# A change to a kernel

A Trainium2 kernel in raw Bass. Each change is traced through the code before it is run; then its result is given, and at the end why.

## The inputs

From the reference program:

~~~python
D_MODEL = 1024
BATCH = 1
SEQ = 1024
DEPTH = 2
DEC_BATCH = 8
DEC_SEQ = 8
PAST_LEN = 512
PAGE_SIZE = 128
N_META = 16
N_EVEN = (DEPTH + 1) // 2
N_ODD = DEPTH // 2
CONV_A_CH = D_MODEL // 2
CONV_A_WIDTH = 31
N_HEADS_B = 8
HEAD_DIM_B = (D_MODEL // 2) // N_HEADS_B
ATT_B_CH = N_HEADS_B * HEAD_DIM_B
Q_BLOCK = 128
FORGET_BIAS_INIT = 3.0
SCONV_CH = D_MODEL // 2
SCONV_WIDTH = 3
POOL_CH = D_MODEL // 2
POOL_WINDOWS = (2, 4, 8, 16)
N_POOL_GROUPS = len(POOL_WINDOWS)
POOL_GROUP_CH = POOL_CH // N_POOL_GROUPS
POOL_HIST = max(POOL_WINDOWS) - 1
D_FF = ((8 * D_MODEL // 3 + 255) // 256) * 256
EVEN_IN = 2 * CONV_A_CH + 3 * ATT_B_CH + N_HEADS_B
EVEN_MIX = CONV_A_CH + ATT_B_CH
ODD_IN = 3 * SCONV_CH + POOL_CH
ODD_MIX = SCONV_CH + POOL_CH
DEEPNORM_ALPHA = float((2 * DEPTH) ** 0.25)
DEEPNORM_BETA = float((8 * DEPTH) ** -0.25)
LN_EPS = 1e-5
kernel_name = "hybrid_conformer_fox_shortconv_pool_step"
~~~

The reference program's inputs, by name, type and shape:

~~~text
x_prompt: float32 [1, 1024, 1024]
x_sample: float32 [8, 8, 1024]
cache_k: float32 [40, 1, 128, 8, 64]
cache_v: float32 [40, 1, 128, 8, 64]
cache_logf: float32 [40, 1, 128, 8]
page_table: int32 [8, 4]
state_conv_a: float32 [8, 1, 30, 512]
state_sconv: float32 [8, 1, 2, 512]
state_pool: float32 [8, 1, 15, 512]
meta_tokens: float32 [16, 1024]
w_in_even: float32 [1, 1024, 2568]
b_forget: float32 [1, 8]
w_dw_a: float32 [1, 31, 512]
b_dw_a: float32 [1, 512]
ln_a_g: float32 [1, 512]
ln_a_b: float32 [1, 512]
w_out_even: float32 [1, 1024, 1024]
w_in_odd: float32 [1, 1024, 2048]
w_sconv: float32 [1, 3, 512]
w_pool_mix: float32 [1, 4, 128, 128]
pool_scale: float32 [1, 512]
w_out_odd: float32 [1, 1024, 1024]
ln_mix_g: float32 [2, 1024]
ln_mix_b: float32 [2, 1024]
w_ffn_gate: float32 [2, 1024, 2816]
w_ffn_up: float32 [2, 1024, 2816]
w_ffn_down: float32 [2, 2816, 1024]
ln_ffn_g: float32 [2, 1024]
ln_ffn_b: float32 [2, 1024]
~~~

## The kernel

This version passes the check below. Parts that the changes do not touch are left out, as marked.

~~~python
from contextlib import ExitStack
import numpy as np
import concourse.bass as bass
from concourse import mybir
F32 = mybir.dt.float32
F32R = mybir.dt.float32r
I32 = mybir.dt.int32
ALU = mybir.AluOpType
ACT = mybir.ActivationFunctionType
AX_X = mybir.AxisListType.X
P = 128
D = 1024
KT = D // P
META, SEQ = 16, 1024
TP = META + SEQ
NS, NQ = 8, 8
T = TP + NS * NQ
NC = 3
C = T // NC
HALF = D // 2
HT = HALF // P
NH, HD = 8, 64
CW, SW, PW = 31, 3, 16
HA, HS, HP = CW - 1, SW - 1, PW - 1
# ... lines 25 to 32 left out
NTT = (T + P - 1) // P
EA, ES, EP = HA + TP + NS * (HA + NQ), HS + TP + NS * (HS + NQ), HP + TP + NS * (HP + NQ)
R_DW, R_BDW, R_LAG, R_LAB, R_SC, R_PS = 0, 31, 32, 33, 34, 37
R_MG, R_MB, R_FG, R_FB, R_ALL = 38, 42, 46, 50, 54
# ... lines 37 to 48 left out
TU_X, TU_PAR, TU_SA, TU_A, TU_KV, TU_LF, TU_LFS, TU_ST, TU_Y = 0, 18, 19, 21, 23, 41, 42, 43, 45
# ... lines 50 to 74 left out
def build(nc, t):
    ctx = ExitStack()
    with ctx:
# ... lines 78 to 81 left out
        def sem(name):
            return ctx.enter_context(nc.semaphore(name))
        CST, o = at("CST", 16512, [P, K_SEL])
        PRT, o = at("PRT", o, [P, HT, R_ALL])
# ... lines 86 to 91 left out
        AH, o = at("AH", A0, [P, KT, T], F32R)
        AL, B0 = at("AL", o, [P, KT, T], F32R)
        R0 = B0 + 12 * T * 4
        QKV, _ = at("QKV", B0, [P, 12, T])
        AEXT, o = at("AEXT", R0, [P, HT, EA])
        CACC, _ = at("CACC", o, [P, T])
        STA, o = at("STA", B0 + 11 * T * 4, [HA, HALF])
        STB, _ = at("STB", o, [NS * NQ, HALF])
        S, o = at("S", R0 + 26400, [P, 2, C])
        HF, _ = at("HF", o, [P, 2, C])
        ACMP, _ = at("ACMP", o, [P, HT, NS, NQ])
        SELC, _ = at("SELC", o, [P, NS, NH, NQ])
# ... lines 104 to 107 left out
        HH, o = at("HH", B0, [P, 2, T], F32R)
        HL, o = at("HL", o, [P, 2, T], F32R)
        Y, o = at("Y", o, [P, KT, T])
# ... lines 111 to 114 left out
        YCA, o = at("YCA", B0 + 8 * T * 4, [P, HT, C])
# ... lines 116 to 121 left out
        PIN, o = at("PIN", o, [R_ALL, HALF])
        SIN, o = at("SIN", o, [P, 2, HALF])
        STG, o = at("STG", A0, [P, 4, HALF])
        LFZ, o = at("LFZ", o, [NH, 3, T])
        LFC, o = at("LFC", o, [NH, TP])
        LCH, o = at("LCH", o, [NH, TP], F32R)
        LCL, o = at("LCL", o, [NH, TP], F32R)
        LFO, o = at("LFO", o, [P, NTT, NH])
# ... lines 130 to 135 left out
        VP, o = at("VP", o, [P, 2, NTT, P])
        PT, o = at("PT", o, [P, 2, NTT, P])
        KS2, o = at("KS2", o, [96, 2, TP], F32R)
        QBA, o = at("QBA", o, [32, TP])
# ... lines 140 to 155 left out
        MIX, o = at("MIX", B0, [P, HT, ES + T + EP])
        YEXT, BG, PEXT = MIX[:, :, 0:ES], MIX[:, :, ES:ES + T], MIX[:, :, ES + T:]
        assert (ES + T + EP) * 4 <= 4 * T * 4
        T1, o = at("T1", o, [P, EP + 1])
        T2, o = at("T2", o, [P, EP + 1])
        DH, o = at("DH", o, [P, T], F32R)
        WMR, _ = at("WMR", o, [P, HT, P])
        DL, o = at("DL", o, [P, T], F32R)
# ... lines 164 to 170 left out
        YO, _ = at("YO", A0, [P, 4, D])
        PS = ctx.enter_context(nc.psum_tensor("PS", [P, 8, 512], F32))
        XT = nc.dram_tensor("x_spill", [P, KT, T], F32, kind="Internal").ap()
        LFD = nc.dram_tensor("lf_spill", [NS * NH, NQ], F32, kind="Internal").ap()
# ... lines 175 to 181 left out
        def history(tile, h, k, s0, n):
            v = tile[:, k, h + TP:h + TP + NS * (h + NQ)].rearrange("p (s e) -> p s e", s=NS)
            return v[:, s0:s0 + n, 0:h]
        def by_seq(ap):
            return ap.rearrange("p (s e) -> p s e", s=NS)
        def row(k, r):
            return PRT[:, k % HT, r + k // HT:r + k // HT + 1]
# ... lines 189 to 191 left out
        w_hi, w_lo = sem("w_hi"), sem("w_lo")
        t_done, t_free = sem("t_done"), sem("t_free")
        x_hi, x0_ready, xt_copy = sem("x_hi"), sem("x0_ready"), sem("xt_copy")
        xt_sent = [sem("xt_sent0"), sem("xt_sent1")]
        gu_done, s_ready, gu_free = sem("gu_done"), sem("s_ready"), sem("gu_free")
        hh_ready, h_ready = sem("hh_ready"), sem("h_ready")
        d_done, d_free = sem("d_done"), sem("d_free")
        acmp_ready, sta_sent, acc_step, acc_done, conv_done = (sem("acmp_ready"), sem("sta_sent"), sem("acc_step"),
# ... lines 200 to 207 stand in the diff
        qk_done, nm_ready, exp_done, rc_ready, pn_ready = (sem("qk_done"), sem("nm_ready"), sem("exp_done"),
                                                           sem("rc_ready"), sem("pn_ready"))
        ta_done, tb_done, pta_ready, ptb_ready = sem("ta_done"), sem("tb_done"), sem("pta_ready"), sem("ptb_ready")
        pv_done, att_evac = sem("pv_done"), sem("att_evac")
        lfr_in, lfs_page, lfs_in, sel_in, cs_ready, cq_ready, sel_ready = (
            sem("lfr_in"), sem("lfs_page"), sem("lfs_in"), sem("sel_in"), sem("cs_ready"), sem("cq_ready"), sem("sel_ready"))
        kr_in, vr_in = [sem("kr_in0"), sem("kr_in1")], [sem("vr_in0"), sem("vr_in1")]
# ... lines 215 to 221 left out
        m_ready, y_in = sem("m_ready"), [sem(f"y_in{i}") for i in range(KT)]
        ln_part, ln_sum, ln_mean, ln_cen, ln_sq, ln_sum2, ln_var, ln_sd, ln_rs, ln_nrm = (
            sem("ln_part"), sem("ln_sum"), sem("ln_mean"), sem("ln_cen"), sem("ln_sq"), sem("ln_sum2"), sem("ln_var"),
            sem("ln_sd"), sem("ln_rs"), sem("ln_nrm"))
        ln_xf, ln_hi, x_ready, xt_spill = sem("ln_xf"), sem("ln_hi"), sem("x_ready"), sem("xt_spill")
        od_in, od_zero, wm_in, wm_hi, wm_lo, od_t = (sem("od_in"), sem("od_zero"), sem("wm_in"), sem("wm_hi"),
                                                     sem("wm_lo"), sem("od_t"))
        cmp_ready, ot_done, ot_free, os_sent, df_ready, dh_ready, dl_ready, mix_done, mix_evac, tap = (
            sem("cmp_ready"), sem("ot_done"), sem("ot_free"), sem("os_sent"), sem("df_ready"), sem("dh_ready"),
            sem("dl_ready"), sem("mix_done"), sem("mix_evac"), sem("tap"))
        oc_done, pool_step = sem("oc_done"), sem("pool_step")
        yo_sent, pool_out = [sem("yo_sent0"), sem("yo_sent1"), sem("yo_sent2"), sem("yo_sent3")], sem("pool_out")
        w_ug = t["w_in_even"][0].rearrange("(k p) n -> p k n", p=P)
        w_odd = t["w_in_odd"][0].rearrange("(k p) n -> p k n", p=P)
        w_out = [t[n][0].rearrange("(k p) n -> p k n", p=P) for n in ("w_out_even", "w_out_odd")]
        w_g = [t["w_ffn_gate"][i].rearrange("(k p) n -> p k n", p=P) for i in range(2)]
        w_u = [t["w_ffn_up"][i].rearrange("(k p) n -> p k n", p=P) for i in range(2)]
        w_d = [t["w_ffn_down"][i] for i in range(2)]
        def raw_cols(pos):
            return RAW[:, pos, :].rearrange("p (k m) -> p k m", k=KT)
        def token_pieces(i):
            lo, hi = i * P, min((i + 1) * P, T)
            spans = [(0, META, "meta_tokens"), (META, TP, "x_prompt"), (TP, T, "x_sample")]
# ... lines 245 to 248 left out
        xin_count = [16 * sum(len(token_pieces(j)) for j in range(i % 3, i + 1, 3)) for i in range(NTT)]
        tw = [min(P, T - i * P) for i in range(NTT)]
# ... lines 251 to 253 left out
        def att_units():
            na = nb = 0
            for a in range(36):
                i = ORDER[(a // 9) % 2][a % 9]
                groups = (i + 4) // 4
                yield a, (a // 9) % 2, a // 18, i, (P if i < 8 else META), min(P * (i + 1), TP), na, nb
# ... lines 260 to 274 left out
        def _(sp):
            def load(n, pos, src):
                sp.wait_ge(w_lo, n - 3)
                sp.dma_start(raw_cols(pos) if len(src.shape) == 3 else RAW[:, pos, :], src).then_inc(w_loaded[pos], 16)
            def cols(w, m):
                return w[:, :, bass.ds(m * P, P)]
            sp.dma_start(CST[:], t["consts"][:, 0:K_SEL]).then_inc(s_cst, 16)
            for i in range(NTT):
                if i >= 3:
# ... lines 284 to 291 stand in the diff
            with sp.Fori(0, 3) as it:
                for n in range(4):
                    load(2 * ST_QKV + 4 * it + n, n, cols(w_ug, 4 * it + n + 2 * HT))
            for n in range(4):
                load(2 * ST_OUT0 + n, (2 * ST_OUT0 + n) % 4, w_out[0][:, :, n * P:(n + 1) * P])
            kv = [t[n][0, 0].rearrange("t h d -> t (h d)") for n in ("k_prompt", "v_prompt")]
            kvs = [t[n].rearrange("s a q h d -> (s a q) (h d)") for n in ("k_sample", "v_sample")]
            for i in range(NTT):
                for j in range(2):
                    u = 2 * i + j
                    sp.wait_ge(t_free, 4 + TU_KV + u + 1)
                    if i < 8:
                        sp.dma_start(kv[j][i * P:(i + 1) * P, :], STG[:, u % 4, :]).then_inc(stg_sent[u % 4], 16)
                    else:
                        sp.dma_start(kv[j][i * P:TP, :], STG[0:META, u % 4, :]).then_inc(stg_sent[u % 4], 16)
                        sp.dma_start(kvs[j], STG[META:META + NS * NQ, u % 4, :]).then_inc(stg_sent[u % 4], 16)
# ... lines 308 to 310 left out
            with sp.Fori(0, 2) as it:
                sp.wait_ge(pv_done, 1 + 36 * it)
                for j in range(2):
                    c = bass.ds((2 * it + j) * P, P)
                    sp.dma_start(VP[:, j, 0:8, :], vd[0:8 * P].rearrange("(b p) n -> p b n", p=P)[:, :, c]).then_inc(vp_ready[j], 16)
                    sp.dma_start(VP[0:META, j, 8, :], vd[8 * P:TP, c]).then_inc(vp_ready[j], 16)
# ... lines 317 to 333 left out
            with sp.Fori(0, NS // 2 - 1) as it:
# ... lines 335 to 340 left out
            def ffn_weights(f):
# ... lines 342 to 348 left out
                with sp.Fori(0, NG // 2) as it:
# ... lines 350 to 368 left out
        def _(gp):
# ... lines 370 to 375 left out
            for i in range(2):
                gp.dma_start(SIN[0:4 * HA, i, :], sca[4 * HA * i:4 * HA * (i + 1), :]).then_inc(s_sin, 16)
# ... lines 378 to 381 left out
            gp.memset(AEXT[:, :, 0:HA], 0.0).then_inc(ext_zero, 1)
            gp.dma_start(t["conv_a_sample"][:, 0, 0:HA - NQ, :], t["state_conv_a"][:, 0, NQ:HA, :]).then_inc(pool_out, 16)
            gp.dma_start(t["pool_sample"][:, 0, 0:HP - NQ, :], t["state_pool"][:, 0, NQ:HP, :]).then_inc(pool_out, 16)
            for i in range(NTT):
# ... lines 386 to 388 left out
            with gp.Fori(0, NS) as s:
# ... lines 390 to 393 left out
            gp.wait_ge(gu_free, 2 + GU_QKV)
            for k in range(HT):
                gp.tensor_copy(ACMP[:, k, :, :], sample_cols(AEXT, HA, k)).then_inc(acmp_ready, 1)
            gp.wait_ge(t_free, 4 + TU_A + 1)
            gp.dma_start(t["conv_a_prompt"][0, 0], STA[:]).then_inc(sta_sent, 16)
            gp.wait_ge(t_free, 4 + TU_A + 2)
            for s in range(NS):
                gp.dma_start(t["conv_a_sample"][s, 0, HA - NQ:HA, :], STB[s * NQ:(s + 1) * NQ, :]).then_inc(sta_sent, 16)
            k, acc, tmp, steps = HT - 1, HF[:].rearrange("p b n -> p (b n)"), S[:].rearrange("p b n -> p (b n)"), [0]
            def pool_op(ins):
                steps[0] += 1
                ins.then_inc(pool_step, 1)
                gp.wait_ge(pool_step, steps[0])
            for lo, hi in ((0, TP // 2), (TP // 2, TP)):
                m = hi - lo
                pieces = [(acc[:, 0:m], tmp[:, 0:m], lambda j: prompt_cols(AEXT, HA, k, lo, hi, HA - j))]
                if hi == TP:
                    pieces.append((by_seq(acc[:, m:m + NS * NQ]), by_seq(tmp[:, m:m + NS * NQ]), lambda j: sample_cols(AEXT, HA, k, HA - j)))
                for j in range(CW):
                    for out, part, src in pieces:
                        if j == 0:
                            pool_op(gp.tensor_scalar(out, src(j), row(k, R_DW), row(k, R_BDW), ALU.mult, ALU.add))
                        else:
                            pool_op(gp.tensor_scalar(part, src(j), row(k, R_DW + j), 1.0, ALU.mult, ALU.mult))
# ... lines 418 to 438 stand in the diff
            for i in range(4):
                gp.wait_ge(stg_sent[i], 16 * STG_ALL[i])
            gp.sem_inc(ab_open, 1)
            with gp.Fori(0, 2) as it:
                for a, h2, j, i, m, n, _, _ in ATT:
                    gp.wait_ge(rc_ready, 36 * it + a + 1)
                    gp.nop(nofuse=True)
                    gp.tensor_scalar(PB[0:m, a % 3, 0:n], PB[0:m, a % 3, 0:n], ST4[0:m, 2, a:a + 1], 1.0,
                                     ALU.mult, ALU.mult).then_inc(pn_ready, 1)
            gp.wait_ge(att_evac, 1 + 72)
            gp.dma_start(SELC[:].rearrange("p s h q -> p (s h q)"), t["consts"][:, K_SEL:K_ALL]).then_inc(sel_in, 16)
            gp.dma_start(LFS[:, PAST:KS], LFD).then_inc(lfs_in, 16)
# ... lines 451 to 462 left out
            with gp.Fori(0, NC) as it:
                cc = bass.ds(it * C, C)
                gp.wait_ge(la_var, it + 1)
                gp.tensor_tensor(YSA[:], AEXT[:, 0:2, cc], AEXT[:, 2:4, cc], ALU.add).then_inc(la_sum, 1)
# ... lines 467 to 525 left out
            def store_y(c):
                n = sum(len(YPIECES[x]) for x in range(c))
                for a, w in YPIECES[c]:
                    gp.wait_ge(t_free, 4 + TU_Y + 2 * (n + 1))
                    dst = t["y_prompt"][0, a - META:a - META + w, :] if a < TP else t["y_sample"].rearrange("s q d -> (s q) d")
# ... lines 531 to 537 left out
        def _(pe):
# ... lines 539 to 541 left out
            def mm3(out, wh, wl, xh, xl, first, last):
                pe.matmul(out, wh, xh, start=first, stop=False)
                pe.matmul(out, wh, xl, start=False, stop=False)
                return pe.matmul(out, wl, xh, start=False, stop=last)
            def transposes(u, bank, pieces):
                pe.wait_ge(t_free, u + 1)
                for out, src, idn in pieces:
                    m = pe.transpose(out, src, idn)
                m.then_inc(t_done, 1)
            def gu_stage(stage, pos, unit, par, before=None):
                pe.wait_ge(w_lo, 2 * stage + 2)
                for c in range(NC):
                    if before:
                        before(c)
                    pe.wait_ge(gu_free, unit + c + 1)
                    for w in range(2):
                        out = PS[:, 2 * ((par + c) % 2) + w, 0:C]
                        for k in range(KT):
                            ks = slice(k * P, (k + 1) * P)
                            m = mm3(out, WHI[:, pos + w, ks], WLO[:, pos + w, ks], AH[:, k, chunk(c)], AL[:, k, chunk(c)],
                                    k == 0, k == KT - 1)
                    m.then_inc(gu_done, 1)
# ... lines 564 to 577 left out
            def gu_unit(pos, unit, par, c):
                pe.wait_ge(gu_free, unit + 1)
                for w in range(2):
                    for k in range(KT):
                        ks = slice(k * P, (k + 1) * P)
                        m = mm3(PS[:, 2 * par + w, 0:C], WHI[:, pos + w, ks], WLO[:, pos + w, ks], AH[:, k, chunk(c)], AL[:, k, chunk(c)],
                                k == 0, k == KT - 1)
                m.then_inc(gu_done, 1)
            def gu_stage(stage, pos, unit, par, before=None):
                pe.wait_ge(w_lo, 2 * stage + 2)
                for c in range(NC):
                    if before:
                        before(c)
                    gu_unit(pos, unit + c, (par + c) % 2, c)
            def head(ln, st, unit):
# ... lines 593 to 595 left out
                for c in range(NC):
                    pe.wait_ge(x_ready, 12 * ln + 4 * (c + 1))
                    for j in range(2):
                        pe.wait_ge(w_lo, 2 * (st + j) + 2)
                        gu_unit(2 * (st + j) % 4, unit + 2 * c + j, j, c)
                        if j == 0 and c == 0:
                            mean(ln, 2)
# ... lines 603 to 614 stand in the diff
                                      for j in range(HT)])
            pe.wait_ge(s_sin, 32)
            for i in range(2):
# ... lines 618 to 628 stand in the diff
            pe.wait_ge(acmp_ready, HT)
            u = TU_A + 1
            transposes(u, 4 + u % 4, [(PS[0:NS * NQ, 4 + u % 4, k * P:(k + 1) * P], ACMP[:, k, :, :].rearrange("p s e -> p (s e)"), IDN)
                                      for k in range(HT)])
            with pe.Fori(0, 3) as it:
                for j in range(2):
                    gu_stage(ST_QKV + 2 * it + j, 2 * j, GU_QKV + 6 * it + 3 * j, 3 * j)
            pe.wait_ge(wf_lo, 1)
            pe.wait_ge(t_free, 4 + TU_KV)
            for c in range(NC):
                for k in range(KT):
                    m = mm3(PS[0:NH, 4 + c, 0:C], WFH[:, k, :], WFL[:, k, :], AH[:, k, chunk(c)], AL[:, k, chunk(c)], k == 0, k == KT - 1)
                m.then_inc(f_done, 1)
            pe.wait_ge(gu_free, 2 + GU_FF0)
            pe.wait_ge(f_act, NC)
            for i in range(NTT):
# ... lines 645 to 649 left out
            u = TU_LF
            transposes(u, 4 + u % 4, [(PS[0:tw[i], 4 + u % 4, NH * i:NH * (i + 1)], LFZ[:, 2, i * P:i * P + tw[i]], IDN[0:NH, 0:NH])
                                      for i in range(NTT)])
            pe.wait_ge(t_free, 4 + TU_LF + 1)
            pe.wait_ge(idr_ready, 2)
            def scores(it, a, h2, j, i, m, n, na, nb):
# ... lines 656 to 662 left out
                for b in range((n + 511) // 512):
# ... lines 664 to 670 left out
                    mm = pe.matmul(out, QS2[:, h2, ms], KS2[:, h2, lo:hi], start=False, stop=True)
# ... lines 672 to 698 left out
            with pe.Fori(0, 2) as it:
# ... lines 700 to 710 left out
            pe.wait_ge(t_free, 4 + TU_LFS + 1)
            pe.wait_ge(qbd_zero, 2)
            def turn_keys(s, j, loads):
                pe.wait_ge(kr_in[j], 64 * loads)
# ... lines 715 to 732 left out
            def sample_values(s, j, loads):
# ... lines 734 to 741 left out
                pe.wait_ge(vr_in[j], 80 * loads)
# ... lines 743 to 755 left out
            with pe.Fori(0, NC) as it:
# ... lines 757 to 760 left out
            def out_product(layer, st, dn):
                for q in range(4):
                    pos = 2 * (st + q) % 4
                    pe.wait_ge(w_lo, 2 * (st + q) + 2)
# ... lines 765 to 776 left out
            def ffn(f):
# ... lines 778 to 780 left out
                def down(g, par, last=False):
                    pos = 2 * (st + 3 * par + 2) % 4
                    pe.wait_ge(w_lo, 2 * (st + 3 * g) + 6)
                    for c in range(NC):
                        if last and c == 2:
# ... lines 786 to 795 left out
                def group(g, par, last=False):
                    for j in range(2):
                        gu_stage(st + 3 * g + j, 2 * (st + 3 * par + j) % 4, gu + 6 * g + 3 * j, 3 * j)
                    down(g, par, last)
                head(2 * f, st, gu)
                down(0, 0)
                with pe.Fori(0, NG // 2 - 1) as it:
# ... lines 803 to 805 left out
                group(NG - 1, 0, last=True)
            out_product(0, ST_OUT0, DN_OUT0)
            ffn(0)
            def mix(i):
                pe.wait_ge(gu_free, 2 + GU_ODD + 6 * (i + 1))
# ... lines 811 to 820 left out
            for i in range(HT):
                if i:
                    gu_stage(ST_ODD + 2 * i, 2 * ST_ODD % 4, GU_ODD + 6 * i, 0)
# ... lines 824 to 833 left out
                if i:
                    gu_stage(ST_ODD + 2 * i + 1, (2 * ST_ODD + 2) % 4, GU_ODD + 6 * i + 3, 1)
                if i == 0:
                    pe.wait_ge(wm_lo, 1)
                    pe.wait_ge(t_free, 4 + TU_ST + 2)
# ... lines 839 to 844 left out
            pe.wait_ge(gu_free, 2 + GU_FF1 + 6 * NG)
# ... lines 846 to 861 left out
        def _(act):
# ... lines 863 to 870 left out
            def split(stage, pos, it2=None):
                for j in range(2):
                    n = 2 * stage + j
                    act.wait_ge(w_loaded[pos + j], 16 * it2 if it2 is not None else 16 * (n // 4 + 1))
                    act.copy(WHI[:, pos + j, :], RAW[:, pos + j, :]).then_inc(w_hi, 1)
            def loads(stage_base, it):
                return stage_base // 2 + it + 1
            def x_tile(i):
                for h in range(2):
                    u = 2 * i + h
                    act.wait_ge(t_done, u + 1)
                    src = PS[:, 4 + u % 4, :].rearrange("p (k n) -> p k n", k=4)[:, :, 0:tw[i]]
                    act.copy(AH[:, 4 * h:4 * h + 4, i * P:i * P + tw[i]], src).then_inc(x_hi, 1)
# ... lines 884 to 902 stand in the diff
            act.wait_ge(xt_sent[1], 16 * 4)
            act.wait_ge(t_free, 4 + TU_A)
            for it in range(3):
                for j in range(2):
                    st = ST_QKV + 2 * it + j
                    split(st + 1, 2 * (1 - j))
                    for c in range(NC):
                        gated(GU_QKV + 6 * it + 3 * j + c, (3 * j + c) % 2, ACT.Copy, S, QKV[:, 4 * it + 2 * j, chunk(c)])
            act.wait_ge(f_done, NC)
            act.wait_ge(s_bf, 16)
            for c in range(NC):
                act.activation(LFZ[:, 0, chunk(c)], PS[0:NH, 4 + c, 0:C], ACT.Identity, bias=BF[:, 0:1]).then_inc(f_act, 1)
            act.wait_ge(f_act, NC)
            act.activation(LFZ[:, 1, :], LFZ[:, 0, :], ACT.Abs).then_inc(f_act, 1)
            act.wait_ge(f_act, NC + 1)
            act.activation(LFZ[:, 1, :], LFZ[:, 1, :], ACT.Exp, scale=-1.0).then_inc(f_act, 1)
            act.wait_ge(f_act, NC + 2)
# ... lines 920 to 925 stand in the diff
            def expo(it, a, h2, j, i, m, n, na, nb):
                base = (0, 3)[a % 2]
                act.wait_ge(nm_ready, 36 * it + a + 1)
                src = PS[0:m, base:base + (n + 511) // 512, :].rearrange("p b n -> p (b n)")[:, 0:n]
                act.activation(PB[0:m, a % 3, 0:n], src, ACT.Exp, bias=ST4[0:m, 0, a:a + 1],
                               accum_out=ST4[0:m, 1, a:a + 1]).then_inc(exp_done, 1)
# ... lines 932 to 951 left out
            with act.Fori(0, 2) as it:
# ... lines 953 to 999 left out
            with act.Fori(0, NC) as it:
# ... lines 1001 to 1010 left out
                for k in range(HT):
                    act.activation(AEXT[:, k, cc], YCA[:, k, :], ACT.Silu, bias=row(k, R_LAB), scale=row(k, R_LAG)).then_inc(la_act, 1)
# ... lines 1013 to 1017 left out
            for c in range(NC):
                for q in range(4):
                    src = AEXT if q < 2 else QKV
# ... lines 1021 to 1032 left out
            def finish(ln, c):
                k, layer, cc = 3 * ln + c, ln // 2, chunk(c)
                g, b = ((R_MG, R_MB), (R_FG, R_FB))[ln % 2]
                for q in range(5):
                    if q < 4:
                        act.wait_ge(ln_nrm, 4 * k + q + 1)
                        for o in (2 * q, 2 * q + 1):
                            last = act.activation(Y[:, o, cc], Y[:, o, cc], ACT.Identity, bias=row(o, b + 2 * layer), scale=row(o, g + 2 * layer))
                        last.then_inc(ln_xf, 1)
# ... lines 1042 to 1062 left out
            def out_product(st, dn):
                for q in range(4):
                    if q:
                        act.wait_ge(d_done, dn + 6 * q)
                    split(st + q + 1, 2 * (st + q + 1) % 4)
            def hidden(g, f, gu, j, c, u=None):
                u = 3 * j + c if u is None else u
                v, par = 66 * f + 6 * g + u, u % 2
                gated(gu + 6 * g + u, par, ACT.Silu, S)
                act.wait_ge(gu_free, 2 + gu + 6 * g + u + 1)
                act.copy(HH[:, j, chunk(c)], HF[:, par, :]).then_inc(hh_ready, 1)
            def ffn(f):
                st, gu, dn = ffn_units(f)
                def split_next():
                    act.wait_ge(d_done, dn)
                    split(st + 1, 2 * (st + 1) % 4)
                head(2 * f, split_next, lambda j, c: hidden(0, f, gu, j, c, 2 * c + j), lambda: split(st + 2, 2 * (st + 2) % 4))
                split(st + 3, 2 * (st + 3) % 4)
                def group(it, par, last=False):
                    g = 2 * it + (1 if par else 2)
                    for j in range(3):
# ... lines 1084 to 1086 left out
                        for e in range(0 if last and j == 2 else 2):
# ... lines 1088 to 1092 left out
                with act.Fori(0, NG // 2 - 1) as it:
# ... lines 1094 to 1096 left out
                group(NG // 2 - 1, 0, last=f == 1)
# ... lines 1098 to 1103 left out
            def odd_unit(i, n, j, c):
                if j == 0:
                    gated(GU_ODD + 6 * i + n, n % 2, ACT.Copy, S)
                else:
                    gated(GU_ODD + 6 * i + n, n % 2, ACT.Copy, S, BG[:, i, chunk(c)])
            def odd_next():
                act.wait_ge(d_done, DN_OUT1)
                split(ST_ODD + 1, (2 * ST_ODD + 2) % 4)
            head(1, odd_next, lambda j, c: odd_unit(0, 2 * c + j, j, c), lambda: split(ST_ODD + 2, 2 * ST_ODD % 4))
            act.wait_ge(xt_spill, 48)
            for i in range(HT):
                for j in range(2 if i else 0):
                    split(ST_ODD + 2 * i + j + 1, 2 * (ST_ODD + j + 1) % 4)
# ... lines 1117 to 1124 left out
                act.copy(DH[:], DF[i][:, 0:T]).then_inc(dh_ready, 1)
# ... lines 1126 to 1130 left out
            act.wait_ge(oc_done, HT)
# ... lines 1132 to 1147 left out
        def _(dve):
            dve.sem_inc(t_free, 4)
            dve.sem_inc(gu_free, 2)
# ... lines 1151 to 1159 left out
            def split_slot(n, pos, j):
                dve.wait_ge(w_hi, n + j + 1)
                low(WLO[:, pos + j, :], RAW[:, pos + j, :], WHI[:, pos + j, :]).then_inc(w_lo, 1)
            def split(n, pos):
                for j in range(2):
                    split_slot(n, pos, j)
            def split_stage(s):
                split(2 * s, 2 * s % 4)
            def x_tile(i):
                for h in range(2):
                    u, cols = 2 * i + h, slice(i * P, i * P + tw[i])
# ... lines 1171 to 1191 stand in the diff
                if (c + 1) * C > TP:
                    last = op(sample_cols(tile, h, k), slice(TP - lo, C), True)
                return last
            def product(par, s_tile):
                def op(out, cols, seq):
                    a, b = PS[:, 2 * par + 1, cols], s_tile[:, par, cols]
                    return dve.tensor_tensor(out, by_seq(a) if seq else a, by_seq(b) if seq else b, ALU.mult)
                return op
            def plain(par):
                def op(out, cols, seq):
# ... lines 1202 to 1207 stand in the diff
                    dve.wait_ge(ext_zero, 1)
                    dve.wait_ge(gu_free, 2 + 3 * (k + 1))
                    if k:
                        dve.wait_ge(conv_done, k)
                    for j in range(CW):
                        if steps:
                            dve.wait_ge(acc_step, steps)
                        acc_p, acc_s = CACC[:, 0:TP], by_seq(CACC[:, TP:T])
                        in_p, in_s = prompt_cols(AEXT, HA, k, 0, TP, HA - j), sample_cols(AEXT, HA, k, HA - j)
                        if j == 0:
                            for acc, src in ((acc_p, in_p), (acc_s, in_s)):
# ... lines 1219 to 1221 left out
                            for acc, src in ((acc_p, in_p), (acc_s, in_s)):
                                dve.scalar_tensor_tensor(acc, src, row(k, R_DW + j), acc, ALU.mult, ALU.add).then_inc(acc_step, 1)
                            steps += 2
                        else:
                            dve.scalar_tensor_tensor(acc_p, in_p, row(k, R_DW + j), acc_p, ALU.mult, ALU.add)
                            dve.scalar_tensor_tensor(acc_s, in_s, row(k, R_DW + j), acc_s, ALU.mult, ALU.add).then_inc(acc_done, 1)
                            dve.wait_ge(acc_done, k + 1)
# ... lines 1229 to 1241 stand in the diff
            for u, tile, rows in ((TU_A, STA, HA), (TU_A + 1, STB, NS * NQ)):
                dve.wait_ge(t_done, u + 1)
                dve.tensor_copy(tile[:], PS[0:rows, 4 + u % 4, :]).then_inc(t_free, 1)
            for q in range(6):
                split_stage(ST_QKV + q + 1)
                if q == 5:
                    dve.wait_ge(sta_sent, 16 * (1 + NS))
                for c in range(NC):
                    n = 3 * q + c
                    dve.wait_ge(s_ready, GU_QKV + n + 1)
                    dve.tensor_copy(QKV[:, 2 * q + 1, chunk(c)], PS[:, 2 * (n % 2) + 1, 0:C]).then_inc(gu_free, 1)
                    for _ in range(TAPS):
# ... lines 1254 to 1259 stand in the diff
            dve.tensor_tensor_scan(LFC[:], CST[0:NH, K_ONE:K_ONE + 1].to_broadcast([NH, TP]), LFZ[:, 2, 0:TP], 0.0,
                                   ALU.mult, ALU.add).then_inc(c_ready, 1)
            dve.wait_ge(c_hi, 1)
            low(LCL[:], LFC[:], LCH[:]).then_inc(c_lo, 1)
            for n in range(2 * NTT):
                u = TU_KV + n
                dve.wait_ge(t_done, u + 1)
# ... lines 1267 to 1269 left out
                dve.tensor_copy(STG[0:rows, n % 4, :], PS[0:rows, 4 + u % 4, :]).then_inc(t_free, 1)
            u = TU_LF
            dve.wait_ge(t_done, u + 1)
            dve.tensor_copy(LFO[:, 0:8, :], PS[:, 4 + u % 4, 0:8 * NH].rearrange("p (b h) -> p b h", b=8))
            dve.tensor_copy(LFO[0:tw[8], 8, :], PS[0:tw[8], 4 + u % 4, 8 * NH:9 * NH]).then_inc(t_free, 1)
# ... lines 1275 to 1282 left out
            def turned(it, a, h2, j, i, m, n, na, nb):
# ... lines 1284 to 1287 left out
                if i == 8:
                    dve.wait_ge(ta_done, NA * it + na + 2)
                    dve.tensor_copy(PT[0:META, a % 2, 8, 0:m], PS[0:META, 5, 0:m]).then_inc(pta_ready, 1)
            dve.wait_ge(ab_open, 1)
            def head_low(it, x, part):
                h2 = x % 2
                own, other = slice(HD * h2, HD * (h2 + 1)), slice(HD * (1 - h2), HD * (2 - h2))
                if part == 0:
                    dve.wait_ge(qk_hi, 16 * it + 4 * x + 1)
                    src = QKV[own, bass.ds(2 * it + x // 2 + HT, 1), 0:TP].rearrange("p a n -> p (a n)")
                    low(KS2[0:HD, h2, :], src, KS1[own, h2, :]).then_inc(qk_lo, 1)
# ... lines 1299 to 1302 left out
                else:
                    dve.tensor_scalar(QS2[64:96, h2, :], QBA[:], CST[0:32, bass.ds(K_MSK + 4 * it + x, 1)], None, ALU.mult).then_inc(qk_lo, 1)
            with dve.Fori(0, 2) as it:
# ... lines 1306 to 1316 left out
            dve.wait_ge(t_done, TU_LFS + 1)
            dve.tensor_copy(LFS[:, 0:PAST], PS[0:64, 6, :]).then_inc(t_free, 1)
            dve.wait_ge(t_free, 4 + TU_LFS + 1)
# ... lines 1320 to 1334 left out
            with dve.Fori(0, NC) as it:
                softmax(2 * it, 0)
                dve.wait_ge(la_mean, it + 1)
                for q in range(2):
                    qs = slice(2 * q, 2 * q + 2)
                    dve.tensor_tensor(YCA[:, qs, :], AEXT[:, qs, bass.ds(it * C, C)], two(PS[:, 7, 0:C]), ALU.subtract).then_inc(la_cen, 1)
# ... lines 1341 to 1349 left out
            for c in range(NC):
                for q in range(4):
                    src, qs = AEXT if q < 2 else QKV, slice(2 * q, 2 * q + 2)
# ... lines 1353 to 1392 left out
            def out_product(layer, st, dn):
                for q in range(4):
                    split_stage(st + q + 1)
# ... lines 1396 to 1405 left out
            def hidden(g, f, gu, j, c, u=None):
                u = 3 * j + c if u is None else u
                unit, v, par = gu + 6 * g + u, 66 * f + 6 * g + u, u % 2
                dve.wait_ge(s_ready, unit + 1)
                dve.tensor_tensor(HF[:, par, :], S[:, par, :], PS[:, 2 * par + 1, 0:C], ALU.mult).then_inc(gu_free, 1)
                dve.wait_ge(hh_ready, v + 1)
                low(HL[:, j, chunk(c)], HF[:, par, :], HH[:, j, chunk(c)]).then_inc(h_ready, 1)
            def down(g, f, dn, split_slot, first=False, last=False):
                for c in range(NC):
                    for o in range(KT):
                        n = 8 * c + o
                        if last and c == 2 and o % 2 == 0:
# ... lines 1418 to 1426 left out
            def ffn(f):
                st, gu, dn = ffn_units(f)
                head(2 * f, lambda: split_stage(st + 1), lambda j, c: hidden(0, f, gu, j, c, 2 * c + j), lambda: split_stage(st + 2))
                down(0, f, dn, lambda j: split_slot(2 * (st + 3), 2 * (st + 3) % 4, j), first=True)
                def group(it, par, last=False):
                    g = 2 * it + (1 if par else 2)
                    s0 = st + (3 if par else 6)
                    for j in range(2):
                        split(2 * (s0 + j + 1) + 12 * it, 2 * (s0 + j + 1) % 4)
                        for c in range(NC):
                            hidden(g, f, gu, j, c)
                    down(g, f, dn, lambda j: None if last and f == 1 else split_slot(2 * (s0 + 3) + 12 * it, 2 * (s0 + 3) % 4, j), last=last)
                with dve.Fori(0, NG // 2 - 1) as it:
# ... lines 1440 to 1442 left out
                group(NG // 2 - 1, 0, last=True)
# ... lines 1444 to 1457 left out
            def odd_unit(i, n, j, c):
                dve.wait_ge(s_ready, GU_ODD + 6 * i + n + 1)
                if j == 0:
                    to_ext(YEXT, HS, i, c, product(n % 2, S)).then_inc(gu_free, 1)
                else:
                    to_ext(PEXT, HP, i, c, plain(n % 2)).then_inc(gu_free, 1)
            head(1, lambda: split_stage(ST_ODD + 1), lambda j, c: odd_unit(0, 2 * c + j, j, c), lambda: split_stage(ST_ODD + 2))
            dve.wait_ge(xt_spill, 48)
            for u, bank, tile, h in ((TU_ST, 7, YEXT, HS), (TU_ST + 1, 4, PEXT, HP)):
                dve.wait_ge(t_done, u + 1)
                for k in range(HT):
                    last = dve.tensor_copy(history(tile, h, k, 0, NS), by_seq(PS[:, bank, NS * h * k:NS * h * (k + 1)]))
                last.then_inc(t_free, 1)
            dve.wait_ge(od_zero, 2)
            for i in range(HT):
                for j in range(2 if i else 0):
                    split_stage(ST_ODD + 2 * i + j + 1)
                    for c in range(NC):
                        odd_unit(i, 3 * j + c, j, c)
                if i == 0:
                    dve.wait_ge(wm_hi, 1)
                    low(WML[:], WMR[:], WMH[:]).then_inc(wm_lo, 1)
                    dve.wait_ge(t_free, 4 + TU_ST + 2)
                if i:
                    dve.wait_ge(ot_done, i)
                dve.wait_ge(gu_free, 2 + GU_ODD + 6 * (i + 1))
                y_new, p_new = sample_cols(YEXT, HS, i), sample_cols(PEXT, HP, i)
                dve.tensor_copy(by_seq(CMP[:, 0:NS * HS]), y_new[:, :, NQ - HS:])
                dve.tensor_copy(by_seq(CMP[:, NS * HS:]), p_new).then_inc(cmp_ready, 1)
# ... lines 1487 to 1489 left out
                for j in range(SW):
                    for acc, src in ((T1[:, 0:TP], prompt_cols(YEXT, HS, i, 0, TP, HS - j)),
                                     (by_seq(T1[:, TP:T]), sample_cols(YEXT, HS, i, HS - j))):
# ... lines 1493 to 1496 left out
                dve.tensor_tensor(BG[:, i, :], BG[:, i, :], T1[:, 0:T], ALU.mult).then_inc(oc_done, 1)
# ... lines 1498 to 1508 left out
                dve.scalar_tensor_tensor(by_seq(df[:, TP:T]), sums, 1.0 / w, p_new, ALU.mult, ALU.subtract).then_inc(df_ready, 1)
# ... lines 1510 to 1512 left out
                low(DL[:], df[:, 0:T], DH[:]).then_inc(dl_ready, 1)
# ... lines 1514 to 1522 left out
            def y_rows(c):
                n = sum(len(YPIECES[x]) for x in range(c))
                for a, w in YPIECES[c]:
                    for h in range(2):
                        u = 2 * n + h
                        dve.wait_ge(t_done, TU_Y + u + 1)
                        if n >= 4:
                            dve.wait_ge(yo_sent[n % 4], 16 * (n // 4))
                        dve.tensor_copy(YO[0:w, n % 4, h * HALF:(h + 1) * HALF], PS[0:w, u % 4, :]).then_inc(t_free, 1)
# ... lines 1532 to 1544 left out
_OUTS = [("y_prompt", (1, SEQ, D)), ("y_sample", (NS, NQ, D)), ("k_prompt", (1, 1, TP, NH, HD)), ("v_prompt", (1, 1, TP, NH, HD)),
         ("logf_prompt", (1, 1, TP, NH)), ("conv_a_prompt", (1, 1, HA, HALF)), ("sconv_prompt", (1, 1, HS, HALF)),
         ("pool_prompt", (1, 1, HP, HALF)), ("k_sample", (NS, 1, NQ, NH, HD)), ("v_sample", (NS, 1, NQ, NH, HD)),
         ("logf_sample", (NS, 1, NQ, NH)), ("conv_a_sample", (NS, 1, HA, HALF)), ("sconv_sample", (NS, 1, HS, HALF)),
         ("pool_sample", (NS, 1, HP, HALF))]
def kernel(**inputs):
# ... lines 1551 to 1562 left out
    return tuple(r.results[0][f"out_{name}"] for name, _ in _OUTS)
~~~

## The check

Each version is built for the chip and then run in the instruction-level simulator with its race detector on. The run must end, and the outputs must be finite and agree with the reference within bounds. A version can fail by a data race, a semaphore race, a deadlock, NaN or inf, wrong values, a read of memory that it has not written, or a refusal by the build. The simulator fills memory that was never written with NaN and refuses most reads of bytes that still belong to an earlier tile. The race detector takes semaphore waits and drains, with what follows from them, as order. Queue order serves between TensorE's matmuls and transposes, except in the row-tile case below; on another engine it does not order a compute instruction's write after an earlier compute instruction's read, whatever the distance. It also counts as data races, when nothing orders them, two engines on one PSUM bank and 32-partition quadrant, reads included; two matmuls from different row tiles of one tiling mode into one bank and quadrant; and two Pool instructions in which different Q7 cores both read or both write the same 16 partitions, the cores being counted from each operand's start partition. A wait on an engine's compute instruction covers its earlier compute instructions. Most reads of SBUF or PSUM bytes last written under another tensor's name are refused, padding included.

## Change 1, to the kernel above

~~~diff
--- before.py
+++ after.py
@@ -200,8 +200,8 @@
                                                               sem("acc_done"), sem("conv_done"))
         wf_hi, wf_lo, f_done, f_act, lf_ready, lfo_ready = (sem("wf_hi"), sem("wf_lo"), sem("f_done"), sem("f_act"),
                                                             sem("lf_ready"), sem("lfo_ready"))
-        c_ready, c_hi, c_lo, kb_sent, kb_zero, lfd_sent = (sem("c_ready"), sem("c_hi"), sem("c_lo"), sem("kb_sent"),
-                                                           sem("kb_zero"), sem("lfd_sent"))
+        c_ready, c_hi, c_lo, kb_sent, kb_fill, lfd_sent = (sem("c_ready"), sem("c_hi"), sem("c_lo"), sem("kb_sent"),
+                                                           sem("kb_fill"), sem("lfd_sent"))
         stg_ready, stg_sent, ab_open = sem("stg_ready"), [sem(f"stg_sent{i}") for i in range(4)], sem("ab_open")
         idr_ready, qk_hi, qk_lo = sem("idr_ready"), sem("qk_hi"), sem("qk_lo")
         vp_ready = [sem("vp_ready0"), sem("vp_ready1")]
@@ -284,8 +284,8 @@
                     sp.wait_ge(t_done, 2 * (i - 2))
                 for r, n, name, first in token_pieces(i):
                     sp.dma_start(XIN[r:r + n, i % 3, :], xsrc[name][first:first + n, :]).then_inc(s_xin[i % 3], 16)
-                if i == 2:
-                    for n in range(4):
+                if i in (2, 5):
+                    for n in (0, 1) if i == 2 else (2, 3):
                         sp.dma_start(raw_cols(n), cols(w_ug, (1 - n % 2) * HT + n // 2)).then_inc(w_loaded[n], 16)
             for n in range(4, 8):
                 load(n, n % 4, cols(w_ug, (1 - n % 2) * HT + n // 2))
@@ -418,21 +418,6 @@
                             pool_op(gp.tensor_tensor(out, out, part, ALU.add))
                 n = m + (NS * NQ if hi == TP else 0)
                 pool_op(gp.tensor_copy(AEXT[:, k, lo:lo + n], acc[:, 0:n]))
-            gp.wait_ge(t_free, 4 + TU_LF + 1)
-            gp.dma_start(t["logf_prompt"][0, 0, 0:8 * P].rearrange("(b p) h -> p b h", p=P), LFO[:, 0:8, :]).then_inc(pool_out, 16)
-            gp.dma_start(t["logf_prompt"][0, 0, 8 * P:TP], LFO[0:META, 8, :]).then_inc(pool_out, 16)
-            gp.dma_start(t["logf_sample"].rearrange("s a q h -> (s a q) h"), LFO[META:META + NS * NQ, 8, :]).then_inc(pool_out, 16)
-            gp.dma_start(LFD.rearrange("(s h) q -> h s q", s=NS), by_seq(LFZ[:, 2, TP:T])).then_inc(lfd_sent, 16)
-            gp.memset(KS2[64:96, :, :].bitcast(F32), 1.0).then_inc(kb_zero, 1)
-            gp.wait_ge(kb_zero, 1)
-            gp.memset(QBA[:], -1.0).then_inc(kb_zero, 1)
-            gp.wait_ge(kb_zero, 2)
-            gp.wait_ge(c_lo, 1)
-            for j in range(2):
-                gp.dma_start(KS2[64:72, j, :], LCH[:]).then_inc(kb_sent, 16)
-                gp.dma_start(KS2[72:80, j, :], LCL[:]).then_inc(kb_sent, 16)
-            gp.dma_start(QBA[16:24, :], LCH[:].bitcast(F32)).then_inc(kb_sent, 16)
-            gp.dma_start(QBA[24:32, :], LCL[:].bitcast(F32)).then_inc(kb_sent, 16)
             gp.wait_ge(kb_sent, 96)
             gp.wait_ge(lfd_sent, 16)
             gp.wait_ge(pool_out, 16 * 5)
@@ -603,12 +588,19 @@
                         if j == 0 and c == 1:
                             variance(ln, 2)
             pe.wait_ge(s_cst, 16)
-            for i in range(NTT):
+            def x_turn(i):
                 pe.wait_ge(s_xin[i % 3], xin_count[i])
                 for h in range(2):
                     u = 2 * i + h
                     transposes(u, 4 + u % 4, [(PS[:, 4 + u % 4, P * j:P * j + tw[i]], XIN[0:tw[i], i % 3, (4 * h + j) * P:(4 * h + j + 1) * P],
                                                IDN[0:tw[i], 0:tw[i]]) for j in range(4)])
+            for c in range(NC):
+                for i in range(3 * c, 3 * c + 3):
+                    x_turn(i)
+                if c == 0:
+                    pe.wait_ge(w_lo, 2)
+                pe.wait_ge(t_free, 4 + 6 * (c + 1))
+                gu_unit(0, c, c % 2, c)
             pe.wait_ge(s_par, 160)
             u = TU_PAR
             transposes(u, 4 + u % 4, [(PS[:, 4 + u % 4, R_ALL * j:R_ALL * (j + 1)], PIN[:, j * P:(j + 1) * P], IDN[0:R_ALL, 0:R_ALL])
@@ -618,11 +610,8 @@
                 u, n = TU_SA + i, 4 * HA
                 transposes(u, 4 + u % 4, [(PS[:, 4 + u % 4, n * j:n * (j + 1)], SIN[0:n, i, j * P:(j + 1) * P], IDN[0:n, 0:n])
                                           for j in range(HT)])
-            with pe.Fori(0, 2) as it:
-                for j in range(2):
-                    def x_split(c):
-                        pe.wait_ge(t_free, 4 + 6 * (c + 1))
-                    gu_stage(2 * it + j, 2 * j, 6 * it + 3 * j, 3 * j, x_split)
+            for k in range(1, HT):
+                gu_stage(k, 2 * k % 4, 3 * k, 3 * k)
             pe.wait_ge(gu_free, 2 + GU_QKV)
             u = TU_A
             transposes(u, 4 + u % 4, [(PS[0:HA, 4 + u % 4, k * P:(k + 1) * P], AEXT[:, k, TP:HA + TP], IDN) for k in range(HT)])
@@ -884,19 +873,19 @@
                     if i >= 2:
                         act.wait_ge(xt_sent[i % 2], 16 * (i // 2))
                     act.copy(XTT[:, i % 2, 4 * h:4 * h + 4, 0:tw[i]], src).then_inc(xt_copy, 1)
-            for i in range(3):
-                x_tile(i)
-            split(0, 0)
-            for i in range(3, NTT):
-                x_tile(i)
             def gated(unit, par, func, s_tile, bank0_to=None):
                 act.wait_ge(gu_done, unit + 1)
                 act.activation(s_tile[:, par, :] if bank0_to is None else bank0_to, PS[:, 2 * par, 0:C], func).then_inc(s_ready, 1)
-            with act.Fori(0, 2) as it:
-                for j in range(2):
-                    split(2 * it + j + 1, 2 * (1 - j), loads(0, it) if j == 0 else loads(2, it))
-                    for c in range(NC):
-                        gated(6 * it + 3 * j + c, (3 * j + c) % 2, ACT.Sigmoid, S)
+            for c in range(NC):
+                for i in range(3 * c, 3 * c + 3):
+                    x_tile(i)
+                if c != 1:
+                    split(c // 2, c)
+                gated(c, c % 2, ACT.Sigmoid, S)
+            for k in range(1, HT):
+                split(k + 1, 2 * (k + 1) % 4)
+                for c in range(NC):
+                    gated(3 * k + c, (3 * k + c) % 2, ACT.Sigmoid, S)
             act.wait_ge(s_wf, 16)
             act.copy(WFH[:], WFR[:]).then_inc(wf_hi, 1)
             act.wait_ge(xt_sent[0], 16 * 5)
@@ -920,6 +909,18 @@
             act.activation(LFZ[:, 1, :], LFZ[:, 1, :], ACT.Ln, bias=1.0).then_inc(f_act, 1)
             act.wait_ge(c_ready, 1)
             act.copy(LCH[:], LFC[:]).then_inc(c_hi, 1)
+            act.wait_ge(kb_fill, 2)
+            act.wait_ge(c_lo, 1)
+            for j in range(2):
+                act.dma_start(KS2[64:72, j, :].bitcast(F32), LCH[:].bitcast(F32)).then_inc(kb_sent, 16)
+                act.dma_start(KS2[72:80, j, :].bitcast(F32), LCL[:].bitcast(F32)).then_inc(kb_sent, 16)
+            act.dma_start(QBA[16:24, :], LCH[:].bitcast(F32)).then_inc(kb_sent, 16)
+            act.dma_start(QBA[24:32, :], LCL[:].bitcast(F32)).then_inc(kb_sent, 16)
+            act.dma_start(LFD.rearrange("(s h) q -> h s q", s=NS), LFZ[:, 2, TP:T].rearrange("p (s e) -> p s e", s=NS)).then_inc(lfd_sent, 16)
+            act.wait_ge(t_free, 4 + TU_LF + 1)
+            act.dma_start(t["logf_prompt"][0, 0, 0:8 * P].rearrange("(b p) h -> p b h", p=P), LFO[:, 0:8, :]).then_inc(pool_out, 16)
+            act.dma_start(t["logf_prompt"][0, 0, 8 * P:TP], LFO[0:META, 8, :]).then_inc(pool_out, 16)
+            act.dma_start(t["logf_sample"].rearrange("s a q h -> (s a q) h"), LFO[META:META + NS * NQ, 8, :]).then_inc(pool_out, 16)
             act.wait_ge(ab_open, 1)
             act.copy(IDR[:], IDN).then_inc(idr_ready, 1)
             act.copy(MKR[:], CST[:, K_MASK:K_MASK + P]).then_inc(idr_ready, 1)
@@ -1171,21 +1172,6 @@
                     dve.wait_ge(xt_copy, u + 1)
                     src = PS[:, 4 + u % 4, :].rearrange("p (k n) -> p k n", k=4)[:, :, 0:tw[i]]
                     low(AL[:, 4 * h:4 * h + 4, cols], src, AH[:, 4 * h:4 * h + 4, cols]).then_inc(t_free, 1)
-            for i in range(3):
-                x_tile(i)
-            split_stage(0)
-            for i in range(3, NTT):
-                x_tile(i)
-            u = TU_PAR
-            dve.wait_ge(t_done, u + 1)
-            dve.tensor_copy(PRT[:], PS[:, 4 + u % 4, 0:HT * R_ALL].rearrange("p (k n) -> p k n", k=HT)).then_inc(t_free, 1)
-            for i in range(2):
-                u = TU_SA + i
-                dve.wait_ge(t_done, u + 1)
-                for k in range(HT):
-                    src = PS[:, 4 + u % 4, 4 * HA * k:4 * HA * (k + 1)].rearrange("p (s e) -> p s e", s=4)
-                    last = dve.tensor_copy(history(AEXT, HA, k, 4 * i, 4), src)
-                last.then_inc(t_free, 1)
             def to_ext(tile, h, k, c, op):
                 lo, hi = c * C, min((c + 1) * C, TP)
                 last = op(prompt_cols(tile, h, k, lo, hi), slice(0, hi - lo), False)
@@ -1202,6 +1188,26 @@
                     a = PS[:, 2 * par + 1, cols]
                     return dve.tensor_copy(out, by_seq(a) if seq else a)
                 return op
+            def gated_a(k, c):
+                n = 3 * k + c
+                dve.wait_ge(s_ready, n + 1)
+                to_ext(AEXT, HA, k, c, product(n % 2, S)).then_inc(gu_free, 1)
+            for c in range(NC):
+                for i in range(3 * c, 3 * c + 3):
+                    x_tile(i)
+                if c != 1:
+                    split_stage(c // 2)
+                gated_a(0, c)
+            u = TU_PAR
+            dve.wait_ge(t_done, u + 1)
+            dve.tensor_copy(PRT[:], PS[:, 4 + u % 4, 0:HT * R_ALL].rearrange("p (k n) -> p k n", k=HT)).then_inc(t_free, 1)
+            for i in range(2):
+                u = TU_SA + i
+                dve.wait_ge(t_done, u + 1)
+                for k in range(HT):
+                    src = PS[:, 4 + u % 4, 4 * HA * k:4 * HA * (k + 1)].rearrange("p (s e) -> p s e", s=4)
+                    last = dve.tensor_copy(history(AEXT, HA, k, 4 * i, 4), src)
+                last.then_inc(t_free, 1)
             def taps():
                 steps = 0
                 for k in range(HT - 1):
@@ -1229,13 +1235,11 @@
                             dve.tensor_copy(AEXT[:, k, 0:T], CACC[:]).then_inc(conv_done, 1)
                         yield
             conv = taps()
-            for k in range(HT):
+            for k in range(1, HT):
                 split_stage(k + 1)
                 for c in range(NC):
-                    n = 3 * k + c
-                    dve.wait_ge(s_ready, n + 1)
-                    to_ext(AEXT, HA, k, c, product(n % 2, S)).then_inc(gu_free, 1)
-                    for _ in range(3 if k else 0):
+                    gated_a(k, c)
+                    for _ in range(3):
                         next(conv)
             dve.wait_ge(wf_hi, 1)
             low(WFL[:], WFR[:], WFH[:]).then_inc(wf_lo, 1)
@@ -1254,6 +1258,9 @@
                         next(conv, None)
             for _ in conv:
                 pass
+            dve.wait_ge(f_done, NC)
+            dve.memset(KS2[64:96, :, :].bitcast(F32), 1.0).then_inc(kb_fill, 1)
+            dve.memset(QBA[:], -1.0).then_inc(kb_fill, 1)
             dve.wait_ge(f_act, NC + 3)
             dve.scalar_tensor_tensor(LFZ[:, 2, :], LFZ[:, 0, :], 0.0, LFZ[:, 1, :], ALU.min, ALU.subtract).then_inc(lf_ready, 1)
             dve.wait_ge(lf_ready, 1)
~~~

### Trace

1. Hunks in order.
- Semaphore `kb_zero` is renamed `kb_fill`.
- SP: weight loads into RAW slots 0,1 after x tile 2, slots 2,3 after tile 5 (`w_loaded`, `t_done`).
- Pool: loses the logf, LFD, KS2 and QBA DMAs, both memsets, and its waits on `t_free`, `kb_zero`, `c_lo`.
- PE: x transposes (banks 4-7) interleave with `gu_unit(0, c, c % 2, c)` (banks 0-3); stages 1-3 are unrolled.
- ACT: `x_tile`, `split`, `gated` interleave; ACT takes over the eight moved DMAs.
- DVE: `gated_a(0, c)` writes AEXT before the PRT and history copies; memsets of KS2[64:96] and QBA follow a wait on `f_done`.

2. Constants. T = 1040 + 64 = 1104, C = 368, NTT = 9. Chunk 0 needs tiles 0-2 (columns up to 384), chunk 1 ends at 736 (tiles up to 5), chunk 2 ends at 1104. `t_free >= 4 + 6*(c+1)` gives 10, 16, 22, the counts after 6, 12, 18 `low(AL...)` increments. Each chunk has its inputs.

3. Can the new start deadlock? SP issues tiles 0-2 and slots 0,1. Tile 3 waits for `t_done >= 2`, tile 4 for 4, tile 5 for 6, all given by the PE turns of chunk 0. Slots 2,3 follow at once.
- c=0: PE does u=0..5 with `t_free >= u+1`, fed by DVE x tiles. It waits for `w_lo >= 2`: ACT `split(0, 0)` needs `w_loaded[0,1] >= 16`, then DVE `split_stage(0)`. Unit 0 needs `gu_free >= 1`, and 2 is preloaded. ACT `gated(0)`, then DVE `gated_a(0,0)` brings `gu_free` to 3.
- c=1: tiles 3-5, `t_done` reaches 12. SP tiles 6, 7, 8 need 8, 10, 12. Unit 1 uses banks 2,3.
- c=2: ACT `split(1, 2)` needs `w_loaded[2,3] >= 16*(2//4+1) = 16`, issued after tile 5. PE unit 2 needs `gu_free >= 3`. `w_lo` reaches 4.
ACT's `xt_sent` waits depend on Pool lines 386-388, which are left out. No cycle appears in the printed lines.

4. Stages 1-3. PE `gu_stage(k, 2*k%4, 3k, 3k)`: positions 2, 0, 2, `w_lo >= 4, 6, 8`, parity (3k+c)%2, matching ACT and DVE. ACT `split(2, 0)` now uses the default count: n=4 gives 32, n=6 gives 32, n=8 gives 48. The old `loads` gave 1, 2, 2, 3 loads for stages 1-4, the same values. SP `load(4)` waits for `w_lo >= 1`, so RAW slot 0 has been read.

5. Does `split(2, 0)` overwrite WHI[0,1] while stage 0 still reads it? It follows `gated(2)`, which waits for `gu_done >= 3`. `split(3, 2)` follows `gated(5)`, with `gu_done >= 6`. WLO is covered through `w_hi`, raised after those waits. Both overwrites are ordered.

6. Reuse of S. `gated(n)` writes S[par], last read by DVE unit n-2. PE waited for `gu_free >= n+1` before raising `gu_done` to n+1, and that count includes unit n-2. The chain orders it. In banks 4-7, DVE reads after `xt_copy`, so ACT and DVE do not meet on a bank.

7. AEXT is now written earlier. AEXT sits at R0 = B0 + 52992 and takes 4*1374*4 = 21984 bytes, and S sits at R0 + 26400. Both are written while tiles 3-8 are still loading. The placement of XIN and XTT (in lines 116-121), on which PIN's depends, is left out. YCA starts at B0 + 35328 and takes 5888 bytes, which ends at B0 + 41216, below R0. An overlap cannot be shown from the printed lines. `prompt_cols` and `sample_cols` address the new columns, while history columns and Pool's zeroed 0:HA are separate. The `t_free` order stays 18 x units, then TU_PAR=18, TU_SA=19 and 20. PRT is written before `taps`. DVE's use of PRT in the first tap follows `wait_ge(gu_free, 2 + 3)`. The value 5 was already reached by DVE units 0-2, which now precede the PRT and history copies, so that wait no longer covers them. The first tap runs after `split_stage(2)` and `gated_a(1,0)`, which waits for `s_ready >= 4`. That comes from `gu_done >= 4`, and PE issues unit 3 after the TU_PAR and TU_SA transposes. Those transposes wait for `t_free >= 19, 20, 21` only. The PRT copy raises `t_free` to 23, and the history copies raise it to 24 and 25.

8. Does anything order the PRT and history writes before tap 0? In the old code, unit 0's `gu_free` increment came after those copies on DVE. A wait on an engine's compute instruction covers its earlier compute instructions, so `gu_free >= 5` closed the gap. The new DVE order is: units 0-2, PRT copy, history copies, `split_slot` (`w_lo` 5, 6), unit 3 (`gu_free` 6), then tap j=0 with waits `ext_zero >= 1` and `gu_free >= 5`.
- Tap 0 reads `row(0, R_DW)` from PRT. It also reads `sample_cols(AEXT, HA, 0, HA - j)`, which at j=0 is shifted back by 30 and lands in the history.
- Other routes into DVE: `w_hi >= 5, 6` comes from ACT `split(2,0)`, after `w_loaded` (SP waited for `w_lo >= 1, 2`) and `gu_done >= 3`. All of that precedes the copies.
- `s_ready >= 4` comes from PE stage 1, which waited for `w_lo >= 4`, `gu_free >= 4` and `t_free >= 21`. All are DVE increments earlier than the PRT copy.
- The removed `x_split` waits topped out at 22, also below 23.
- Lines 1219-1221 are left out. They start inside the j == 0 branch, at the place of the operation itself and its step count.
No printed wait covers `t_free >= 23..25`. The Trainium skill, VectorE: DVE Perf Modes, states that the drain does not make a same-engine read-after-write safe and that a semaphore is needed. It also notes that one intervening operation removes the staleness on silicon. The check, however, takes only waits and drains as order outside TensorE. The pair is therefore an unordered write and read on every schedule.

9. Moved DMAs on ACT. The Trainium skill, DMA: Bandwidth & Descriptors, allows casts on the Pool queue only. The KS2 transfers now bitcast both sides to F32, so no cast occurs. `c_lo >= 1` covers LCH and LCL. `c_ready` follows `lf_ready`, which covers LFZ[:, 2]. `kb_fill >= 2` orders the memsets first. The LFD destination has 8 contiguous elements in its last dimension. The counts remain 96, 16 and 80.

10. The memsets. KS2 and QBA alias the AH/AL area. `f_done >= 3` follows the last matmul that reads AH/AL. Start partitions 64 and 0 are legal. ACT's wait on `t_free >= 46` needs DVE's KV copies, which need PE's `f_act` wait, already met. `ab_open` comes later, so no cycle forms.

11. Weighing. No build refusal, deadlock or miscount was found. The fault in step 8 is structural: tap 0 reads PRT and the AEXT history with no wait covering the DVE copies that wrote them. It is met at the first `next(conv)`, early in the run. The values would probably be right, since the DVE queue runs in order, so the forecast is a report from the race detector.

Verdict before the run: it fails with a data race (chance of passing: 17 in 100).

### Result

The version failed with a data race.

~~~text
RaceCondition: Single-core race (core 0)
READ(PRT_50) without proper synchronization with prior op WRITE(PRT_50) which is DVE instruction #27, but this READ is only synchronized with DVE instructions through #26.
Prior Instruction I-14443 : DVE TensorCopy wait:S[t_done]>=19 out=[dt.float32@PRT_50_set:[[216, 128], [1, 216]]] in=[dt.float32@PS_set+3072:[[4096, 128], [1, 216]]]  update:S[t_free]++1
Current Instruction I-14462 : DVE TensorScalarPtr wait:S[gu_free]>=5 out=[dt.float32@CACC_60_set:[[1104, 128], [1, 1040]]] in=[dt.float32@AEXT_59_set:[[5496, 128], [1, 1040]], dt.float32@PRT_50_set:[[216, 128], [1, 1]], dt.float32@PRT_50_set+31:[[216, 128], [1, 1]]] op0=AluOpType.mult reverse0=False op1=AluOpType.add reverse1=False apply_transpose=False is_tensor_scalar_addr=False is_scalar_tensor_tensor=False is_tensor_tensor_scan=False negate_second_output=False  update:S[acc_step]++1
~~~

## Trying a fix

Step 8 found this: I-14443 is the PRT copy, DVE #27, which raises `t_free` to 23. I-14462, tap 0, waits only for `gu_free` 5 and is ordered through #26. The history copies raise 24 and 25. A wait for 25 before `taps` covers both.

~~~diff
--- before.py
+++ after.py
@@ -1209,4 +1209,5 @@
                     last = dve.tensor_copy(history(AEXT, HA, k, 4 * i, 4), src)
                 last.then_inc(t_free, 1)
+            dve.wait_ge(t_free, 4 + TU_A)
             def taps():
                 steps = 0
~~~

4 + TU_A is 25: the preload of 4, 18 x increments, the PRT copy's and two from the history copies, all ahead of the wait on DVE, so it cannot deadlock. Pool's taps wait for `gu_free` 14, past the copies. The run never reached the moved memsets and DMAs, and the left-out placements could hide a second fault there. Their printed counts and waits hold, so a pass is likely. Chance of passing: 82 in 100.

The patched version stopped with an error in the simulator.

~~~text
RuntimeError: Attempt to update semaphore #251 pool_out but it's being used by a software dma
~~~

### A second try, on top of the first

The first fault is gone: the run names no PRT race and ends at another fault that it hid. `pool_out` is first raised by Pool's two DMAs of the conv_a and pool histories, which are software DMAs. The change then has ACT's three logf DMAs, hardware ones, raise the same semaphore, and the simulator refuses a second kind of update. One repair is to give the logf DMAs a semaphore that only ACT's DMAs raise. `lfd_sent` is one in every printed line: the LFD DMA on ACT raises it by 16, so its total becomes 16 * 4, and `pool_out` keeps 16 * 2. Pool, which opens `ab_open`, waits for both totals. This needs no new semaphore and leaves the moved DMAs on ACT. `kb_sent` is raised by ACT alone too, six times for 96, so it needs no change.

~~~diff
--- before.py
+++ after.py
@@ -420,6 +420,6 @@
                 pool_op(gp.tensor_copy(AEXT[:, k, lo:lo + n], acc[:, 0:n]))
             gp.wait_ge(kb_sent, 96)
-            gp.wait_ge(lfd_sent, 16)
-            gp.wait_ge(pool_out, 16 * 5)
+            gp.wait_ge(lfd_sent, 16 * 4)
+            gp.wait_ge(pool_out, 16 * 2)
             for i in range(4):
                 gp.wait_ge(stg_sent[i], 16 * STG_ALL[i])
@@ -919,7 +919,7 @@
             act.dma_start(LFD.rearrange("(s h) q -> h s q", s=NS), LFZ[:, 2, TP:T].rearrange("p (s e) -> p s e", s=NS)).then_inc(lfd_sent, 16)
             act.wait_ge(t_free, 4 + TU_LF + 1)
-            act.dma_start(t["logf_prompt"][0, 0, 0:8 * P].rearrange("(b p) h -> p b h", p=P), LFO[:, 0:8, :]).then_inc(pool_out, 16)
-            act.dma_start(t["logf_prompt"][0, 0, 8 * P:TP], LFO[0:META, 8, :]).then_inc(pool_out, 16)
-            act.dma_start(t["logf_sample"].rearrange("s a q h -> (s a q) h"), LFO[META:META + NS * NQ, 8, :]).then_inc(pool_out, 16)
+            act.dma_start(t["logf_prompt"][0, 0, 0:8 * P].rearrange("(b p) h -> p b h", p=P), LFO[:, 0:8, :]).then_inc(lfd_sent, 16)
+            act.dma_start(t["logf_prompt"][0, 0, 8 * P:TP], LFO[0:META, 8, :]).then_inc(lfd_sent, 16)
+            act.dma_start(t["logf_sample"].rearrange("s a q h -> (s a q) h"), LFO[META:META + NS * NQ, 8, :]).then_inc(lfd_sent, 16)
             act.wait_ge(ab_open, 1)
             act.copy(IDR[:], IDN).then_inc(idr_ready, 1)
~~~

Each of the two semaphores is now raised by one kind of DMA, and Pool waits for full totals, 64 and 32, so no partial count stands for landed data. The remaining risk is a left-out line that waits for `pool_out` beyond 80, which would deadlock, or one that uses `lfd_sent`. The printed outputs suggest neither. A further hidden fault behind the moved DMAs is possible, but a pass is likelier. Chance of passing: 80 in 100.

The patched version passed the check.

The run confirms both repairs together: the wait for 25 and the logf stores on `lfd_sent` pass the check (not run on a chip). The patch cures both faults. DVE now holds its next weight split until the history copies are complete, and `lfd_sent` can no longer be waited on for the LFD store alone. The forecast's "beyond 80" is wrong: `pool_out` now ends at 32 in the printed lines, so a left-out wait above 32 would hang unless left-out lines also raised it. The second try rested on left-out lines here; the pass shows that none of them breaks the new counts, not that none uses either semaphore.

## Why change 1 failed

The rule is the check's: outside TensorE, only waits and drains, with what follows from them, give order. Before the change, units 0 to 2 came after the PRT and history copies on DVE, so `gu_free` 5 covered them. Now that count comes from the last product of chunk 2: 18 `low` into AL, 4 weight splits and 4 products make the 26 instructions that it covers.

The second rule comes from the second run's message: a semaphore in use by software DMAs takes no update of another kind. Before the change, Pool issued all five printed DMAs on `pool_out`, so they were of one kind. The run shows that the simulator refuses the mixture; that a chip would go wrong on it is not shown.

Likely only the checker objects to the first pair (not run on a chip). The Trainium skill, VectorE: DVE Perf Modes, measured that one intervening DVE operation removes a stale same-engine read. Eleven lie between this pair. The checker gives no credit for distance, so it is stricter than that measurement here, and the added wait for 25 likely changes only what the checker sees.

The trace in hindsight. Steps 7 and 8 decided the first run, by the right cause.

Step 1, "the eight moved DMAs", is false: eight lines issue ten DMAs (4 KS2, 2 QBA, 1 LFD, 3 logf).

Step 8, "No printed wait covers `t_free >= 23..25`", holds only for the way to tap 0: `act.wait_ge(t_free, 4 + TU_A)` waits for 25, but comes after ACT's stage 3 units.

Step 9 counted `pool_out` rightly as 80 but did not ask who raises it: two DMAs from Pool and three from ACT. The second run stopped on that mixture.

The first message settles step 8's doubt about the left-out j == 0 lines: the read is synchronized only through #26. Steps 3, 7 and 10 rested on left-out lines (the Pool `xt_sent` increments, the XIN, XTT and PIN placement, the KS2 and QBA placement). The patched version passed, so none of these hid a fault that the check finds.

To carry over. When work is reordered on one engine in raw Bass, take each later wait on that engine's own semaphore, find which instruction now produces the awaited count, and check that every earlier access that the next instruction must follow comes at or before it, or is ordered by another wait or a drain. When a DMA moves to another engine, check also which kinds of DMA then raise its semaphore, not only the total.
